# A change to a kernel

A Trainium2 kernel in Tile. Each change is traced through the code before it is run; then its result is given, and at the end why.

## The inputs

From the reference program:

~~~python
D_MODEL = 1024
BATCH = 1
SEQ = 1024
DEPTH = 1
HEAD_DIM = 64
N_Q_HEADS = 8
N_KV_HEADS = 2
Q_REP = N_Q_HEADS // N_KV_HEADS
ATTN_WIDTH = N_Q_HEADS * HEAD_DIM
KV_WIDTH = N_KV_HEADS * HEAD_DIM
WINDOW = 128
ATTN_BLOCK = 128
N_GMLP_GROUPS = 8
GMLP_WIDTH = D_MODEL - ATTN_WIDTH
GMLP_GROUP_DIM = GMLP_WIDTH // N_GMLP_GROUPS
CHUNK = 128
MIX_WIDTH = ATTN_WIDTH + GMLP_WIDTH
IN_WIDTH = ATTN_WIDTH + 2 * KV_WIDTH + 2 * GMLP_WIDTH
N_EXPERTS = 32
TOP_K = 4
D_FF = D_MODEL
SWIGLU_LIMIT = 7.0
SWIGLU_ALPHA = 1.702
MOE_BLOCK = 128
LN_EPS = 1e-5
DEEPNORM_ALPHA = (2.0 * DEPTH) ** 0.25
DEEPNORM_BETA = (8.0 * DEPTH) ** -0.25
NEG_INF = -1e30
kernel_name = "hybrid_swa_sink_gmlp_moe_deepnorm"
~~~

The reference program's inputs, by name, type and shape:

~~~text
x: float32 [1, 1024, 1024]
w_in: float32 [1, 1024, 1792]
b_in: float32 [1, 1792]
sinks: float32 [1, 8]
ln_v_g: float32 [1, 512]
ln_v_b: float32 [1, 512]
w_spatial: float32 [1, 8, 128, 128]
b_spatial: float32 [1, 8, 128]
w_out: float32 [1, 1024, 1024]
b_out: float32 [1, 1024]
ln1_g: float32 [1, 1024]
ln1_b: float32 [1, 1024]
w_router: float32 [1, 1024, 32]
b_router: float32 [1, 32]
w_gate: float32 [1, 32, 1024, 1024]
b_gate: float32 [1, 32, 1024]
w_up: float32 [1, 32, 1024, 1024]
b_up: float32 [1, 32, 1024]
w_down: float32 [1, 32, 1024, 1024]
b_down: float32 [1, 32, 1024]
ln2_g: float32 [1, 1024]
ln2_b: float32 [1, 1024]
~~~

## The kernel

This version passes the check below. Parts that the changes do not touch are left out, as marked.

~~~python
import math
from contextlib import ExitStack
import concourse.bass as bass
import concourse.tile as tile
from concourse import mybir
from concourse._compat import with_exitstack
F32 = mybir.dt.float32
F32R = mybir.dt.float32r
F16 = mybir.dt.float16
I32 = mybir.dt.int32
AF = mybir.ActivationFunctionType
OP = mybir.AluOpType
AX = mybir.AxisListType
PSUM = bass.MemoryType.PSUM
DRAM = bass.MemoryType.DRAM
S, D, NB = 1024, 1024, 8
ALPHA = 2.0 ** 0.25
EPS = 1e-5
NEG = -1e30
SENT = -3.0e38
BIG = 3.0e38
NE = 32
LIMIT = 7.0
# ... lines 24 to 37 stand in the diff
    def __init__(self, tc, ctx, a):
        self.tc, self.nc, self.a = tc, tc.nc, a
        self.base = ctx.enter_context(tc.tile_pool(name="base", bufs=1))
        self.dram = ctx.enter_context(tc.tile_pool(name="dram", bufs=1, space=DRAM))
    def consts(self):
        nc, p, a = self.nc, self.base, self.a
        self.iden = p.tile([128, 128], F32, name="iden")
        self.amask = p.tile([128, 2, 128], F32, name="amask")
        ones = self.amask[:, 0]
        nc.gpsimd.memset(ones, 1.0)
        nc.gpsimd.affine_select(self.iden, ones, pattern=[[-1, 128]], compare_op=OP.is_equal, fill=0.0,
                                base=0, channel_multiplier=1)
        self.i4 = p.tile([128, 32], F32, name="i4")
        nc.gpsimd.tensor_copy(self.i4, self.iden[:, 0:32])
        for g in range(1, 4):
            nc.gpsimd.tensor_add(self.i4, self.i4, self.iden[:, 32 * g:32 * g + 32])
        self.mhalf = p.tile([128, 8], F32, name="mhalf")
        nc.gpsimd.memset(self.mhalf, -0.5)
        self.iden16 = p.tile([128, 128], F16, name="iden16")
        nc.gpsimd.tensor_copy(self.iden16, self.iden)
        self.ones16 = p.tile([128, 128], F16, name="ones16")
        nc.gpsimd.memset(self.ones16, 1.0)
        self.below = p.tile([128, 128], F16, name="below")
        nc.gpsimd.affine_select(self.below, self.ones16, pattern=[[1, 128]], compare_op=OP.is_gt, fill=0.0,
                                base=0, channel_multiplier=-1)
        self.iota1 = p.tile([128, 256], F16, name="iota1")
        nc.gpsimd.iota(self.iota1, pattern=[[1, 256]], base=1, channel_multiplier=0,
                       allow_small_or_imprecise_dtypes=True)
        self.dummy = p.tile([128, 2], F32, name="dummy")
        nc.gpsimd.iota(self.dummy[:, 0:1], pattern=[[1, 1]], base=S, channel_multiplier=1,
                       allow_small_or_imprecise_dtypes=True)
        nc.gpsimd.tensor_scalar(self.dummy[:, 1:2], self.dummy[:, 0:1], -1.0, None, op0=OP.mult)
        self.tri = p.tile([96, 32], F32, name="tri")
        self.ibd = p.tile([96, 96], F32, name="ibd")
        nc.sync.dma_start(self.ibd, a["slots"])
        for g in range(3):
            gs = slice(32 * g, 32 * g + 32)
# ... lines 75 to 81 left out
        self.ecol = p.tile([32, 1], F16, name="ecol")
        nc.gpsimd.iota(self.ecol, pattern=[[1, 1]], base=0, channel_multiplier=1,
                       allow_small_or_imprecise_dtypes=True)
# ... lines 85 to 89 left out
        self.cum = p.tile([128, NB + 1, NE], F16, name="cum")
        nc.gpsimd.memset(self.cum[:, 0], 0.0)
        self.TS = p.tile([96, NB, 128], F16, name="TS")
        self.FH = p.tile([128, NB], F32, name="FH")
        self.htab = self.dram.tile([S + 128, 2 * D], F16, name="htab")
        self.h32 = self.dram.tile([S + 128, D], F32, name="h32")
        self.acc = self.dram.tile([S + 128, D], F32, name="acc")
    def row(self, pool, name, n, eng=None):
        t = pool.tile([128, n], F32, name=name)
        (eng or self.nc.gpsimd).dma_start(t, self.a[name].to_broadcast([128, n]))
        return t
    def mixer(self):
# ... lines 102 to 105 left out
        self.v = keep.tile([128, NB, 128], F32, name="v")
        self.u = keep.tile([128, 4, S], F32, name="u")
        self.g = keep.tile([128, NB, 512], F32, name="g")
        self.stages()
        with ExitStack() as right:
            def pool(n):
                return right.enter_context(tc.tile_pool(name=n, bufs=1, side="right"))
            self.pl = pool("pl")
            with ExitStack() as main:
                self.px, self.pwt = (main.enter_context(tc.tile_pool(name=n, bufs=1, side="right")) for n in ("px", "pwt"))
# ... lines 116 to 124 stand in the diff
        px, pl, pwt, prw, ps = self.px, self.pl, self.pwt, self.prw, self.ps
        nc.gpsimd.memset(self.kbd[0:64, 1], 0.0)
        nc.gpsimd.memset(self.kbd[64:128, 0], 0.0)
        ORD = ["q0", "q1", "k", "g0", "q2", "g1", "q3", "v", "u0", "u1", "u2", "u3"]
        TCOL = {"q0": 0, "q1": 1, "q2": 2, "q3": 3, "k": 4, "v": 5, "u0": 6, "u1": 7, "u2": 8, "u3": 9}
        seq = [(h, pc) for h in range(2) for pc in ORD]
        RW, W, XR, xh, xl = {}, {}, {}, {}, {}
        units = [(i, z) for i, (h, pc) in enumerate(seq) for z in range(1 if pc in TCOL else 2)]
# ... lines 133 to 137 left out
        def split_w(n):
            t = RW.pop(n)
# ... lines 140 to 156 left out
        def t_mm(i):
            h = seq[i][0]
            (wh, wl), = W.pop(i)
            pt = ps.tile([128, 512], F32, name="psp", bufs=2)
# ... lines 161 to 179 left out
                    pv = ps.tile([128, 4, 128], F32, name="pst", bufs=2)
# ... lines 181 to 224 left out
        P = len(ORD)
# ... lines 226 to 304 left out
    def stages(self):
        nc, a, p, ps = self.nc, self.a, self.pk, self.ps
# ... lines 307 to 311 left out
        self.bs = p.tile([128, 4, 128], F32, name="bs")
        P, ST, PT, PS = {}, {}, {}, {}
        MX = self.MX = {}
# ... lines 315 to 356 left out
                    pp = ps.tile([128, 4, 128], F32, name="pst", bufs=2)
# ... lines 358 to 367 left out
            po = PS[b] = ps.tile([128, 4, 128], F32, name="pso", bufs=2)
# ... lines 369 to 374 left out
        def attend_ml(b):
            mh, ml = MX[b]
            nc.vector.tensor_sub(ml[:, 0:4], PS.pop(b), mh[:, 0:4].bitcast(F32))
        def gate(b):
            mh, ml = mixed(b)
            pg = ps.tile([128, 4, 128], F32, name="pso", bufs=2)
# ... lines 381 to 398 left out
        pt = self.pt = self.left.enter_context(tc.tile_pool(name="pt", bufs=1))
        XB = self.XB = {}
# ... lines 401 to 409 left out
    def weights(self):
        nc, a, pb = self.nc, self.a, self.pb1
        woh = self.woh = [pb.tile([128, 8, 512], F32R, name=f"woh{n}") for n in range(2)]
        wol = self.wol = [pb.tile([128, 8, 512], F32R, name=f"wol{n}") for n in range(2)]
        def wo_split(m):
            w = self.wo[m]
            n, cs = m // 4, slice(128 * (m % 4), 128 * (m % 4) + 128)
            nc.scalar.activation(woh[n][:, :, cs], w, AF.Copy)
            nc.vector.tensor_sub(wol[n][:, :, cs], w, woh[n][:, :, cs].bitcast(F32))
            if m < 3:
                self.wo.append(self.wo_piece(m + 5))
        for m in range(4):
            wo_split(m)
        self.turn(1)
        self.gate(1)
        self.gate_cp(1)
        for m in range(4, 8):
            wo_split(m)
            if m == 4:
                self.load_xb(0)
    def blocks(self):
        nc, a = self.nc, self.a
        pb, pt, ps = self.pb, self.pt, self.ps
        XB, MX = self.XB, self.MX
        woh, wol = self.woh, self.wol
        bout = self.row(pb, "b_out", D, nc.sync)
        l1g = self.row(pb, "ln1_g", D)
        l1b = self.row(pb, "ln1_b", D)
# ... lines 438 to 441 left out
        def xb_mul(b):
            nc.scalar.mul(XB[b], XB[b], ALPHA)
        def xb_add(b):
            nc.gpsimd.tensor_add(XB[b], XB[b], bout)
        def out_mm(b, n):
            mh, ml = MX[b]
            po = PO[b, n] = ps.tile([128, 512], F32, name="psp", bufs=2)
            for k in (4, 5, 6, 7, 0, 1, 2, 3):
                nc.tensor.matmul(po, mh[:, k], woh[n][:, k], start=(k == 4), stop=False)
                nc.tensor.matmul(po, ml[:, k], woh[n][:, k], start=False, stop=False)
                nc.tensor.matmul(po, mh[:, k], wol[n][:, k], start=False, stop=(k == 3))
        def out_add(b, n):
            x = XB[b]
            cs = slice(512 * n, 512 * n + 512)
            nc.vector.tensor_add(x[:, cs], PO.pop((b, n)), x[:, cs])
            if n == 0:
                HT[b] = pb.tile([128, 2, 6], F32, name="bn", bufs=2), pb.tile([128, 4], F32, name="mv", bufs=2)
            nc.vector.bn_stats(HT[b][0][:, n], x[:, cs])
            if n:
                self.scale1(*HT[b])
        def norm1(b):
# ... lines 463 to 472 stand in the diff
            nc.scalar.activation(hi[:, 0], h, AF.Copy, scale=HS)
            nc.vector.scalar_tensor_tensor(hi[:, 1], h, HS, hi[:, 0], op0=OP.mult, op1=OP.subtract,
                                           accum_out=self.FH[:, b:b + 1])
            rows = slice(128 * b, 128 * b + 128)
            nc.sync.dma_start(self.htab[rows], hi.rearrange("p a d -> p (a d)"))
            nc.sync.dma_start(self.h32[rows], h)
            ha = pt.tile([128, D], F32, name="t4k", bufs=3)
# ... lines 480 to 486 stand in the diff
                for c in range(4):
                    k = 4 * n + c
                    nc.tensor.transpose(pp[:, c], h[:, 128 * k:128 * k + 128], self.iden)
                nc.scalar.copy(hT[:, 4 * n:4 * n + 4], pp)
        def route2(b):
            hT = H.pop(b)
            pp = PL[b] = ps.tile([128, 512], F32, name="pst", bufs=2)
            for k in range(8):
                gs = slice(32 * (k % 4), 32 * (k % 4) + 32)
                nc.tensor.matmul(pp[gs, :128], wr[:, k], hT[:, k], start=(k < 4), stop=(k >= 4),
                                 tile_position=(0, 32 * (k % 4)))
        def route2b(b):
            lp = pb.tile([128, 128], F32, name="lp", bufs=1)
            nc.vector.tensor_copy(lp, PL[b][:, :128])
            PL[b] = lp
        def route3(b):
            p2 = ps.tile([128, 512], F32, name="psc", bufs=2)
            nc.tensor.matmul(p2[:, :32], PL.pop(b), self.i4, start=True, stop=True)
            lg = self.LG[:, b, 0:NE]
            nc.vector.tensor_add(lg, p2[:, :32], brow)
            t8 = pb.tile([128, 8], F32, name="t8", bufs=2)
            nc.vector.max(t8, lg)
            gt = pb.tile([128, 44], F32, name="gt", bufs=1)
            nc.vector.tensor_scalar(gt[:, 32:33], t8[:, 0:1], -1.0, None, op0=OP.mult)
            nc.scalar.activation(gt[:, 0:32], lg, AF.Exp, bias=gt[:, 32:33])
            nc.scalar.activation(gt[:, 36:40], t8[:, 0:4], AF.Exp, bias=gt[:, 32:33], accum_out=gt[:, 33:34])
            nc.vector.tensor_copy(self.T8[:, b, 0:4], t8[:, 0:4])
            mr = pb.tile([128, 36], F32, name="mr", bufs=2)
            nc.vector.match_replace(out=mr, in_to_replace=self.T8[:, b], in_values=self.LG[:, b], imm_value=BIG)
            mk = self.M[:, b]
            nc.vector.tensor_scalar(mk, mr[:, 0:NE], 1.0e38, None, op0=OP.is_gt)
            nc.vector.tensor_add(self.cum[:, b + 1], self.cum[:, b], mk)
            TK[b] = gt
        def route4(b):
            gt, mk = TK.pop(b), self.M[:, b]
            p3 = ps.tile([128, 512], F32, name="pst", bufs=2)
            nc.tensor.matmul(p3[:, :32], self.below, mk, start=True, stop=False)
            nc.tensor.matmul(p3[:, :32], self.ones16, self.cum[:, b], start=False, stop=True)
            nc.vector.reciprocal(gt[:, 34:35], gt[:, 33:34])
            nc.vector.scalar_tensor_tensor(gt[:, 0:32], gt[:, 0:32], gt[:, 34:35], mk, op0=OP.mult, op1=OP.mult)
            sk = TK[b] = pb.tile([128, 96], F16, name="sk", bufs=2)
            nc.vector.tensor_copy(sk[:, 32:64], gt[:, 0:32])
            nc.vector.tensor_sub(gt[:, 0:32], gt[:, 0:32], sk[:, 32:64])
            nc.vector.tensor_scalar(sk[:, 64:96], gt[:, 0:32], G2S, None, op0=OP.mult)
            nc.vector.scalar_tensor_tensor(sk[:, 0:32], p3[:, :32], 1.0, mk, op0=OP.add, op1=OP.mult)
        def route5(b):
            p4 = ps.tile([128, 1024], F16, name="pst", bufs=2)
            nc.tensor.transpose(p4[:96, :128], TK.pop(b), self.iden16)
            nc.vector.tensor_copy(self.TS[:, b], p4[:96, :128])
# ... lines 536 to 545 stand in the diff
                for c in (0, 1):
                    do(s.scores_max, b + 1, c)
            do(norm1, b - 1)
            if b:
                do(xb_mul, b)
                do(xb_add, b)
                if b > 1:
                    do(s.attend_ml, b)
            do(route5, b - 3)
            do(route2, b - 2)
            if b:
                for c in (2, 3):
                    do(s.scores_mm, b + 1, c)
                for c in (2, 3):
                    do(s.scores_max, b + 1, c)
                do(s.exps, b + 1)
            do(route2b, b - 2)
            do(norm2, b - 1)
            do(out_mm, b, 0)
            do(out_add, b, 0)
            if b:
                do(s.weigh, b + 1)
            do(norm3, b - 1)
            do(route3, b - 2)
            if b:
                do(s.gate, b + 1)
            if b == 0:
                s.attend_mm(1)
                s.attend_ml(1)
            do(out_mm, b, 1)
            if b:
                do(s.turn, b + 1)
                do(s.gate_cp, b + 1)
            do(route1, b - 1)
            do(out_add, b, 1)
# ... lines 581 to 618 stand in the diff
            if s == NE:
                pieces.append((None, 0, 0))
            prev = [("d", s - 2, 0), ("d", s - 2, 1), ("d", s - 1, 0), ("d", s - 1, 1)]
            for t, (j, hf) in enumerate(((s, 0), (s + 1, 0), (s, 1), (s + 1, 1))):
                if s == NE and t == 2:
                    pieces.append((None, 0, 0))
                for pc in (("g", j, hf), ("u", j, hf), prev[t]):
# ... lines 626 to 636 stand in the diff
            E[j] = nc.sync.value_load(src, min_val=0, max_val=NE - 1)
            BI[j] = self.praw.tile([128, 24], F32, name="bi", bufs=6)
            nc.sync.dma_start(BI[j], a["b_e"][bass.ds(E[j], 1)].rearrange("o p c -> p (o c)"))
        src = a["w_" + kind][bass.ds(E[j], 1), hf].rearrange("o p k c -> p (o k) c")
        for z in range(2):
            w = self.RAW[i, z] = self.praw.tile([128, 4, 512], F32, name="raw", bufs=RB)
            nc.sync.dma_start(w, src[:, 4 * z:4 * z + 4])
    def rank(self):
        nc, p, ps = self.nc, self.pm, self.psr
        self.V = p.tile([128, NB, NE, 4], F16, name="V")
        nc.gpsimd.memset(self.V[:, :, :, 1:2], 1.0)
        nc.gpsimd.iota(self.V[:, :, :, 0:1], pattern=[[128, NB], [0, NE], [0, 1]], base=0, channel_multiplier=1,
                       allow_small_or_imprecise_dtypes=True)
        self.PP = p.tile([128, NB, NE], F16, name="PP")
        w = p.tile([96, 8], F32, name="rkw")
        row = p.tile([128, NE], F32, name="crow")
        tot = p.tile([128, 3, NE], F16, name="tot")
        nc.vector.tensor_copy(tot, self.cum[:, NB:NB + 1].to_broadcast([128, 3, NE]))
        pr = ps.tile([128, 512], F32, name="pr", bufs=2)
# ... lines 656 to 662 left out
        eq = p.tile([96, NE], F32, name="eq")
        nc.vector.scalar_tensor_tensor(eq, row[:96], w[:, 0:1], self.tri, op0=OP.is_equal, op1=OP.mult)
        nc.vector.scalar_tensor_tensor(eq, row[:96], w[:, 0:1], eq, op0=OP.is_gt, op1=OP.add,
                                       accum_out=w[:, 1:2])
        perm = p.tile([96, 96], F16, name="perm")
        nc.vector.tensor_scalar(perm, self.ibd, w[:, 1:2], None, op0=OP.is_equal)
        cnt = p.tile([32, 1], F16, name="cnt")
        nc.vector.tensor_copy(cnt, pr[:32, 65:66])
        pe = ps.tile([128, 512], F32, name="pr", bufs=2)
        nc.tensor.matmul(pe[0:1, 0:32], self.ecol, perm[0:32, 0:32], start=True, stop=True)
        nc.tensor.matmul(pe[0:1, 32:64], cnt, perm[0:32, 0:32], start=True, stop=True)
        self.slot_e = p.tile([1, NE], I32, name="slot_e")
# ... lines 675 to 679 left out
        for j in range(NE):
            nc.gpsimd.memset(self.first[:, j:j + 1], float(CAP[j]))
        nc.gpsimd.tensor_sub(self.over[:, 0:NE], self.slot_c, self.first)
        for g in range(2):
            pv = ps.tile([128, 4, 128], F32, name="pv", bufs=2)
            for i in range(4):
                nc.tensor.matmul(pv[:, i, :96], self.TS[:, 4 * g + i], perm, start=True, stop=True)
            nc.vector.tensor_copy(self.PP[:, 4 * g:4 * g + 4], pv[:, :, 0:32])
# ... lines 688 to 701 stand in the diff
            oh = OH.pop(j)
            pt = ps.tile([128, 512], F32, name="pt", bufs=2)
            for i, (o, m) in enumerate(subs(j)):
                p4 = PT[j, o] = pt[:, 4 * i:4 * i + 4]
                for b in range(NB):
# ... lines 707 to 728 stand in the diff
                XT[j] = pm.tile([128, 2, 8, CAP[j]], F16, name=f"xt{j % 2}", bufs=XB)
            x = XG.pop((j, o))
            for z in range(2):
                pt = XP[j, o, z] = ps.tile([128, 8, 128], F16, name="pt", bufs=2)
                for k in range(8):
                    nc.tensor.transpose(pt[:, k, :m], x[:m, z * D + 128 * k:z * D + 128 * k + 128],
# ... lines 735 to 754 stand in the diff
                for wz, xz in ((0, 0), (0, 1), (1, 0)):
                    nc.tensor.matmul(out, w[:, wz, k, 128 * fc:128 * fc + 128], x[:, xz, k], start=(n == 0), stop=(n == 23))
                    n += 1
        def bc(t, c0, nf, n):
            return t[:, c0:c0 + nf, None].to_broadcast([128, nf, n])
        def groups(j):
            nf = 4 if CAP[j] <= 128 else 2
            return [(f, nf) for f in range(0, 4, nf)]
        def multiply(i):
            kind, j, hf = pieces[i]
            n = CAP[j]
            w = W.pop(i)
            x = (HID if kind == "d" else XT)[j]
            for f, nf in groups(j):
                pt = ps.tile([128, 512], F32, name="p" + kind, bufs=2)
                pt = PG[kind, j, hf, f] = pt[:, :nf * n].rearrange("p (f n) -> p f n", n=n)
                for q in range(nf):
# ... lines 772 to 778 stand in the diff
                nc.vector.scalar_tensor_tensor(out, src, 1.0 / (HS * WS), bc(bi, c, nf, n), op0=OP.mult, op1=OP.add)
        def tmp(nm, n, nf):
            return pm.tile([128, 512], F32, name=nm, bufs=2)[:, :nf * n].rearrange("p (f n) -> p f n", n=n)
        def gate1(j, hf, f, nf):
            n, c = CAP[j], 4 * hf + f
            gv = GV[j, c] = tmp("gv", n, nf)
            evac("g", gv, PG.pop(("g", j, hf, f)), BI[j], c, nf, n)
            nc.vector.tensor_scalar(gv, gv, LIMIT, None, op0=OP.min)
        def gate2(j, c):
            nc.scalar.activation(GV[j, c], GV[j, c], AF.Gelu_apprx_sigmoid)
        def glu1(j, hf, f, nf):
            n, c = CAP[j], 4 * hf + f
            if c == 0:
                HID[j] = pm.tile([128, 2, 8, n], F16, name=f"hid{j % 2}", bufs=2)
            uv = UV[j, c] = tmp("uv", n, nf)
            evac("u", uv, PG.pop(("u", j, hf, f)), BI[j], 8 + c, nf, n)
            nc.vector.tensor_scalar(uv, uv, LIMIT, -LIMIT, op0=OP.min, op1=OP.max)
        def glu3(j, c):
            nc.vector.scalar_tensor_tensor(UV[j, c], UV[j, c], 1.0, GV[j, c], op0=OP.add, op1=OP.mult)
# ... lines 798 to 802 left out
        def down(j, hf, f, nf):
            n = CAP[j]
            c = 4 * hf + f
            if c == 0:
                YT[j] = pm.tile([128, 8, n], F32, name="yt", bufs=1)
            nc.vector.scalar_tensor_tensor(YT[j][:, c:c + nf], PG.pop(("d", j, hf, f)), 1.0 / (ZS * WS),
                                           bc(BI[j], 16 + c, nf, n), op0=OP.mult, op1=OP.add)
        YP = {}
        def turn(j, o, m):
            for g in range(2):
                pt = YP[j, o, g] = ps.tile([128, 4, 128], F32, name="pt", bufs=2)
                for i in range(4):
                    nc.tensor.transpose(pt[:m, i], YT[j][:, 4 * g + i, o:o + m], self.iden)
        def combine(j, o, m):
            y = pm.tile([128, D], F32, name="y", bufs=2)
            for g in range(2):
                nc.scalar.activation(y[:m, 512 * g:512 * g + 512], YP.pop((j, o, g))[:m].rearrange("p a b -> p (a b)"),
                                     AF.Copy, scale=GW[j, o][:m])
            nc.gpsimd.indirect_dma_start(out=self.acc, out_offset=bass.IndirectOffsetOnAxis(ap=IDX[j, o][:m], axis=0),
                                         in_=y[:m], in_offset=None, compute_op=OP.add)
        LA, LD = LALD
        n = len(pieces)
# ... lines 825 to 848 stand in the diff
                        fn(*[{"j": j, "hf": hf, "f": f, "nf": nf, "c": 4 * hf + f}[q] for q in x])
            for st in SEQ[kind]:
                if st == "h0" or st == "h1":
                    for x in sp[int(st[1]):int(st[1]) + 1]:
                        hi(*x)
                elif st == "l0" or st == "l1":
                    for x in sp[int(st[1]):int(st[1]) + 1]:
                        lo(*x)
                elif st == "g1":
                    each("g", gate1, "j", "hf", "f", "nf")
                elif st == "g2":
                    each("g", gate2, "j", "c")
                elif st == "u1":
                    each("u", glu1, "j", "hf", "f", "nf")
                elif st == "u3":
                    each("u", glu3, "j", "c")
                elif st == "u4":
                    each("u", glu4, "j", "c", "nf")
                elif st == "u5":
                    each("u", glu5, "j", "c", "nf")
                elif st == "d1":
                    each("d", down, "j", "hf", "f", "nf")
                else:
                    run(i, st)
            if 0 <= i < n and pieces[i][0]:
                multiply(i)
            run(i, "rows_of")
# ... lines 876 to 896 stand in the diff
            most = pm.tile([1, 1], F32, name="most")
            nc.vector.tensor_scalar(self.over[:, NE:], ok[0:1], -1.0, 1.0, op0=OP.mult, op1=OP.add)
            nc.vector.tensor_reduce(most, self.over, axis=AX.X, op=OP.max)
            nc.vector.tensor_scalar(flag[:, 0:1], most, 0.0, None, op0=OP.max)
            nc.vector.tensor_copy(flag[:, 1:2], self.over[:, NE:])
            some = nc.values_load(flag[0:1, 0:1], min_val=0, max_val=S)
        with tc.If(some > 0):
            with tc.tile_pool(name="rq", bufs=1) as p, tc.tile_pool(name="psq2", bufs=1, space=PSUM) as ps:
                allr = nc.values_load(flag[0:1, 1:2], min_val=0, max_val=1)
                first = p.tile([128, NE], F32, name="firsts")
                for j in range(NE):
                    nc.vector.memset(first[:, j:j + 1], float(CAP[j]))
                nc.vector.tensor_scalar(first, first, ok, None, op0=OP.mult)
                rest = p.tile([1, NE], F32, name="rest")
                nc.vector.tensor_sub(rest, self.slot_c, first[0:1])
                nblk = p.tile([1, NE], I32, name="nblk")
# ... lines 913 to 925 left out
                with tc.For_i(0, NE, 1) as j:
# ... lines 927 to 930 left out
                    at = p.tile([128, 1], F32, name="at")
# ... lines 932 to 943 left out
        nc.vector.tensor_scalar(at, at, 128.0, None, op0=OP.add)
        oh = p.tile([128, NB, 128], F16, name="oh")
        for b in range(NB):
            nc.vector.tensor_scalar(oh[:, b], io, pj[:, b:b + 1], None, op0=OP.is_equal)
        pt = ps.tile([128, 512], F32, name="pa", bufs=1)
# ... lines 949 to 952 left out
        ix = p.tile([128, 1], I32, name="ix")
        nc.vector.scalar_tensor_tensor(t[:, 0:1], t[:, 1:2], self.dummy[:, 1:2], t[:, 0:1], op0=OP.mult, op1=OP.add)
        nc.vector.tensor_scalar(ix, t[:, 0:1], self.dummy[:, 0:1], None, op0=OP.add)
        gw = p.tile([128, 1], F32, name="gw")
        nc.vector.scalar_tensor_tensor(gw, t[:, 3:4], 1.0 / G2S, t[:, 2:3], op0=OP.mult, op1=OP.add)
        x = p.tile([128, D], F32, name="xr")
        nc.gpsimd.indirect_dma_start(out=x, out_offset=None, in_=self.h32,
                                     in_offset=bass.IndirectOffsetOnAxis(ap=ix, axis=0))
# ... lines 961 to 996 left out
        nc.vector.tensor_scalar(y, y, gw, None, op0=OP.mult)
        nc.gpsimd.indirect_dma_start(out=self.acc, out_offset=bass.IndirectOffsetOnAxis(ap=ix, axis=0),
                                     in_=y.rearrange("p a b -> p (a b)"), in_offset=None, compute_op=OP.add)
    BY_DVE = (6, 7)
    def final(self):
# ... lines 1002 to 1004 left out
        mv = p.tile([128, 4, NB], F32, name="mv")
# ... lines 1006 to 1013 left out
        def scale(b):
# ... lines 1015 to 1023 left out
        def add(b):
            if b not in self.BY_DVE:
                nc.gpsimd.tensor_add(x[b], x[b], self.l2b)
            nc.sync.dma_start(a["out"][128 * b:128 * b + 128], x[b])
# ... lines 1028 to 1033 left out
    def scale1(self, st, mv):
        nc = self.nc
        nc.vector.bn_aggr(mv[:, 0:2], st)
        nc.vector.tensor_scalar(mv[:, 1:2], mv[:, 1:2], EPS, None, op0=OP.add)
        nc.gpsimd.tensor_tensor(mv[:, 2:3], mv[:, 1:2], self.mhalf[:, 0:1], op=OP.pow)
    def scale2(self, mv):
        self.nc.vector.tensor_scalar(mv[:, 3:4], mv[:, 0:1], mv[:, 2:3], -1.0, op0=OP.mult, op1=OP.mult)
    def run(self):
        tc = self.tc
        with tc.manual_schedule():
            self.consts()
            self.plan()
            self.held = ExitStack()
            self.keep = self.held.enter_context(tc.tile_pool(name="keep", bufs=1, side="right"))
            with ExitStack() as self.left:
                self.pk = self.left.enter_context(tc.tile_pool(name="pk", bufs=1))
                self.ps = self.left.enter_context(tc.tile_pool(name="psx", bufs=1, space=PSUM))
                self.mixer()
            with tc.tile_pool(name="pm", bufs=1) as self.pm:
                with tc.tile_pool(name="psr", bufs=1, space=PSUM) as self.psr:
                    self.rank()
                self.l2g = self.pm.tile([128, D], F32, name="l2g")
                self.l2b = self.pm.tile([128, D], F32, name="l2b")
                with tc.tile_pool(name="pw", bufs=1) as self.pw, tc.tile_pool(name="psm", bufs=1, space=PSUM) as self.psm:
                    self.moe()
                self.held.close()
                with tc.tile_pool(name="pf", bufs=1) as self.pf:
                    self.final()
                    self.rescue()
@with_exitstack
def hybrid_layer(ctx, tc, a):
    Layer(tc, ctx, a).run()
def lay(x, w_in, b_in, sinks, ln_v_g, ln_v_b, w_spatial, b_spatial, w_out, b_out, ln1_g, ln1_b, w_router, b_router, w_gate, b_gate,
# ... lines 1067 to 1091 left out
    bias = np.stack([b_gate[0], b_up[0], b_down[0]], 1).reshape(NE, 24, 128)
# ... lines 1093 to 1111 left out
~~~

## The check

Each version is built for the chip and then run in the instruction-level simulator with its race detector on. The run must end, and the outputs must be finite and agree with the reference within bounds. A version can fail by a data race, a semaphore race, a deadlock, NaN or inf, wrong values, a read of memory that it has not written, or a refusal by the build. The simulator fills memory that was never written with NaN and refuses most reads of bytes that still belong to an earlier tile. Tile gives a tile its slot at its first write; tiles of one tag take their slots in the order in which the code first writes them, while other ready work may be reordered; a deadlock over slots is found when the kernel is built. The race detector takes semaphore waits and drains, with what follows from them, as order. Queue order serves between TensorE's matmuls and transposes, except in the row-tile case below; on another engine it does not order a compute instruction's write after an earlier compute instruction's read, whatever the distance. It also counts as data races, when nothing orders them, two engines on one PSUM bank and 32-partition quadrant, reads included; two matmuls from different row tiles of one tiling mode into one bank and quadrant; and two Pool instructions in which different Q7 cores both read or both write the same 16 partitions, the cores being counted from each operand's start partition. A wait on an engine's compute instruction covers its earlier compute instructions. Most reads of SBUF or PSUM bytes last written under another tensor's name are refused, padding included.

## Change 1, to the kernel above

~~~diff
--- before.py
+++ after.py
@@ -24,14 +24,15 @@
 HS, WS, ZS = 2.0 ** 4, 2.0 ** 10, 2.0 ** 8
 G2S = 2.0 ** 11
 CAP = [256, 244, 216, 204, 192, 186, 180, 172, 164, 160, 154, 150, 148, 144, 140, 136,
-       132, 130, 126, 124, 120, 118, 114, 110, 106, 104, 102, 98, 96, 92, 88, 80]
+       132, 130, 126, 124, 120, 118, 114, 110, 106, 104, 102, 98, 96, 92, 94, 84]
 XB, WB, RB, GB, LALD = 1, 3, 6, 4, (2, 4)
-EVA, IXP = "g", 1
-EX = ["combine", "xcopy", "onehot", "gather"]
-SEQ = {"g": ["g1", "h0", "g2", "h1", "l0", "l1"] + EX, "u": ["u1", "h0", "h1", "u3", "l0", "u4", "l1", "u5"] + EX,
-       "d": ["d1", "h0", "h1", "l0", "l1"] + EX, None: ["h0", "h1", "l0", "l1"] + EX}
-PAIRS = [0, 8, 7, 9, 6, 10, 5, 11, 4, 12, 3, 13, 2, 14, 1, 15]
-ORDER = [r for i in PAIRS for r in (i, NE - 1 - i)]
+EX = ["onehot", "gather"]
+SEQ = {"g": ["g1", "combine", "xcopy", "h0", "g2", "h1", "l0", "l1"] + EX,
+       "u": ["u1", "combine", "xcopy", "h0", "h1", "u3", "l0", "u4", "l1", "u5"] + EX,
+       "d": ["d1", "combine", "xcopy", "h0", "h1", "l0", "l1"] + EX,
+       None: ["combine", "xcopy", "h0", "h1", "l0", "l1"] + EX}
+PAIRS = [14, 0, 13, 1, 12, 2, 11, 3, 10, 4, 9, 5, 8, 6, 7]
+ORDER = [31, 30] + [r for i in PAIRS for r in (i, 29 - i)]
 CAP = [CAP[r] for r in ORDER]
 NFL = NE * 12
 class Layer:
@@ -116,9 +117,10 @@
                 raw = ExitStack()
                 self.prw = raw.enter_context(tc.tile_pool(name="prw", bufs=1, side="right"))
                 self.project(raw)
-            self.pb1 = self.left.enter_context(tc.tile_pool(name="pb1", bufs=1))
-            self.weights()
         self.pb = self.left.enter_context(tc.tile_pool(name="pb", bufs=1))
+        self.out = ExitStack()
+        self.pb1 = self.out.enter_context(tc.tile_pool(name="pb1", bufs=1))
+        self.weights()
         self.blocks()
     def project(self, raw):
         tc, nc, a = self.tc, self.nc, self.a
@@ -463,10 +465,22 @@
             x = XB[b]
             st, mv = HT.pop(b)
             self.scale2(mv)
-            nc.scalar.activation(x, x, AF.Identity, scale=mv[:, 2:3], bias=mv[:, 3:4])
-            nc.gpsimd.tensor_mul(x, x, l1g)
+            if b < NB - 1:
+                nc.scalar.activation(x, x, AF.Identity, scale=mv[:, 2:3], bias=mv[:, 3:4])
+                nc.gpsimd.tensor_mul(x, x, l1g)
+                return
+            for n in range(2):
+                cs = slice(512 * n, 512 * n + 512)
+                nc.scalar.activation(x[:, cs], x[:, cs], AF.Identity, scale=mv[:, 2:3], bias=mv[:, 3:4])
         def norm2(b):
-            nc.vector.tensor_add(XB[b], XB[b], l1b)
+            x = XB[b]
+            if b < NB - 1:
+                nc.vector.tensor_add(x, x, l1b)
+                return
+            for n in range(2):
+                cs = slice(512 * n, 512 * n + 512)
+                nc.vector.tensor_mul(x[:, cs], x[:, cs], l1g[:, cs])
+                nc.vector.tensor_add(x[:, cs], x[:, cs], l1b[:, cs])
         def norm3(b):
             h = XB[b]
             hi = pt.tile([128, 2, D], F16, name="t4k", bufs=3)
@@ -480,7 +494,7 @@
             nc.gpsimd.tensor_scalar(ha, h, ALPHA, None, op0=OP.mult)
             nc.sync.dma_start(self.acc[rows], ha)
         def route1(b):
-            h = XB.pop(b)
+            h = XB[b]
             hT = H[b] = pt.tile([128, 8, 128], F32, name="t4k", bufs=3)
             for n in range(2):
                 pp = ps.tile([128, 4, 128], F32, name="psc", bufs=2)
@@ -536,10 +550,10 @@
         s = self
         xb_mul(0)
         xb_add(0)
-        for b in range(NB + 3):
-            def do(f, blk, *x):
-                if 0 <= blk < NB:
-                    f(blk, *x)
+        def do(f, blk, *x):
+            if 0 <= blk < NB:
+                f(blk, *x)
+        for b in range(NB - 1):
             if b:
                 for c in (0, 1):
                     do(s.scores_mm, b + 1, c)
@@ -581,38 +595,150 @@
             if b:
                 do(s.attend_mm, b + 1)
             do(route4, b - 2)
-            if b == NB - 2:
-                self.held.close()
-                self.praw = self.held.enter_context(self.tc.tile_pool(name="praw", bufs=1, side="right"))
-            if b == NB - 1:
-                self.choose(NB - 2)
             do(s.load_xb, b + 1)
+        b = NB - 1
+        self.held.close()
+        self.praw = self.held.enter_context(self.tc.tile_pool(name="praw", bufs=1, side="right"))
+        self.choose(b - 2)
+        norm1(b - 1)
+        xb_mul(b)
+        xb_add(b)
+        s.attend_ml(b)
+        route5(b - 3)
+        route2(b - 2)
+        self.chosen()
+        for i in range(3):
+            self.load(i)
+        route2b(b - 2)
+        norm2(b - 1)
+        out_mm(b, 0)
+        out_add(b, 0)
+        self.ahead(0, b - 2)
+        route1(b - 1)
+        norm3(b - 1)
+        route3(b - 2)
+        out_mm(b, 1)
+        self.out.close()
+        self.pr2 = self.held.enter_context(self.tc.tile_pool(name="pr2", bufs=1, side="right"))
+        route2(b - 1)
+        out_add(b, 1)
+        route2b(b - 1)
+        route4(b - 2)
+        self.hi(0, 0)
+        norm1(b)
+        route3(b - 1)
+        norm2(b)
+        route1(b)
+        self.lo(0, 0)
+        route5(b - 2)
+        route4(b - 1)
+        route2(b)
+        route5(b - 1)
+        self.ahead(b - 2, b)
+        norm3(b)
+        route2b(b)
+        route3(b)
+        self.hi(0, 1)
+        route4(b)
+        route5(b)
+        self.ahead(b, b + 1)
+        self.first_rows()
+        self.lo(0, 1)
+        for z in range(2):
+            self.hi(1, z)
     def choose(self, b):
+        nc, p, ps = self.nc, self.praw, self.ps
+        part = p.tile([128, 3, NE], F16, name="part")
+        nc.vector.tensor_copy(part, self.cum[:, b:b + 1].to_broadcast([128, 3, NE]))
+        w = self.chw = p.tile([96, 4], F32, name="chw")
+        row = p.tile([96, NE], F32, name="chr")
+        pr = ps.tile([128, 512], F32, name="pst", bufs=2)
+        nc.tensor.matmul(pr[:96, :NE], self.ones16[:, :96], part[:, 0], start=True, stop=True)
+        nc.tensor.matmul(pr[:96, 64:65], part.rearrange("p a e -> p (a e)"), self.ones16[:, 0:1], start=True, stop=True)
+        nc.vector.tensor_copy(row, pr[:96, :NE])
+        nc.vector.tensor_copy(w[:, 0:1], pr[:96, 64:65])
+        eq = p.tile([96, NE], F32, name="cheq")
+        nc.vector.scalar_tensor_tensor(eq, row, w[:, 0:1], self.tri, op0=OP.is_equal, op1=OP.mult)
+        nc.vector.scalar_tensor_tensor(eq, row, w[:, 0:1], eq, op0=OP.is_gt, op1=OP.add, accum_out=w[:, 1:2])
+        sel = self.sel = p.tile([96, 3, 2], F16, name="chs")
+        nc.gpsimd.memset(sel, 0.0)
+        for g in range(3):
+            gs = slice(32 * g, 32 * g + 32)
+            for i in range(2):
+                nc.vector.tensor_scalar(sel[gs, g, i:i + 1], w[gs, 1:2], NE - 1.0 - i, None, op0=OP.is_equal)
+    def chosen(self):
         nc, p, ps = self.nc, self.base, self.ps
-        part = self.cum[:, b]
-        w = self.pk.tile([32, 4], F32, name="chw")
-        row = self.pk.tile([32, NE], F32, name="chr")
-        pr = ps.tile([128, 512], F32, name="pst", bufs=2)
-        nc.tensor.matmul(pr[:32, :NE], self.ones16[:, :32], part, start=True, stop=True)
-        nc.tensor.matmul(pr[:32, 64:65], part, self.ones16[:, 0:1], start=True, stop=True)
-        nc.vector.tensor_copy(row, pr[:32, :NE])
-        nc.vector.tensor_copy(w[:, 0:1], pr[:32, 64:65])
-        eq = self.pk.tile([32, NE], F32, name="cheq")
-        nc.vector.scalar_tensor_tensor(eq, row, w[:, 0:1], self.tri[:32], op0=OP.is_equal, op1=OP.mult)
-        nc.vector.scalar_tensor_tensor(eq, row, w[:, 0:1], eq, op0=OP.is_gt, op1=OP.add, accum_out=w[:, 1:2])
-        sel = self.pk.tile([32, 2], F16, name="chs")
-        nc.vector.tensor_scalar(sel[:, 0:1], w[:, 1:2], 0.0, None, op0=OP.is_equal)
-        nc.vector.tensor_scalar(sel[:, 1:2], w[:, 1:2], NE - 1.0, None, op0=OP.is_equal)
+        w, sel = self.chw, self.sel
         pe = ps.tile([128, 512], F32, name="pst", bufs=2)
-        nc.tensor.matmul(pe[0:1, 0:2], self.ecol, sel, start=True, stop=True)
+        nc.tensor.matmul(pe[0:1, 0:2], self.ecol, sel[:32, 0], start=True, stop=True)
         self.early = p.tile([1, 2], I32, name="early")
         nc.vector.tensor_copy(self.early, pe[0:1, 0:2])
-        nc.vector.tensor_sub(w[:, 2:3], sel[:, 0:1], sel[:, 1:2])
+        nc.vector.scalar_tensor_tensor(w[:32, 2:3], sel[:32, 0, 0:1], 2.0, sel[:32, 0, 1:2], op0=OP.mult, op1=OP.add)
         self.bump = p.tile([32, 3, NE], F16, name="bump")
         for g in range(3):
-            nc.vector.tensor_scalar(self.bump[:, g], self.iden[:32, :NE], w[:, 2:3], 2048.0, op0=OP.mult, op1=OP.mult)
-        for i in range(3):
-            self.load(i)
+            nc.vector.tensor_scalar(self.bump[:, g], self.iden[:32, :NE], w[:32, 2:3], -2048.0, op0=OP.mult, op1=OP.mult)
+        p = self.praw
+        self.VE = p.tile([128, NB, 2, 4], F16, name="VE")
+        nc.gpsimd.memset(self.VE[:, :, :, 1:2], 1.0)
+        nc.gpsimd.iota(self.VE[:, :, :, 0:1], pattern=[[128, NB], [0, 2], [0, 1]], base=0, channel_multiplier=1,
+                       allow_small_or_imprecise_dtypes=True)
+        self.PE = p.tile([128, NB, 2], F16, name="PE")
+        self.OHE = p.tile([128, NB, CAP[0] + CAP[1]], F16, name="oh", bufs=1)
+        self.FL = p.tile([128, NFL], F32, name="FL")
+        self.nfl = 0
+        self.W, self.IDX, self.GW, self.XG = {}, {}, {}, {}
+    def ahead(self, b0, b1):
+        nc, n = self.nc, b1 - b0
+        pv = self.ps.tile([128, 4, 128], F32, name="pso", bufs=2)
+        for i in range(n):
+            nc.tensor.matmul(pv[:, i // 4, 8 * (i % 4):8 * (i % 4) + 6], self.TS[:, b0 + i],
+                             self.sel.rearrange("p a e -> p (a e)"), start=True, stop=True)
+        for i in range(0, n, 4):
+            m = min(4, n - i)
+            v = pv[:, i // 4, :8 * m].rearrange("p (b q) -> p b q", q=8)
+            bs = slice(b0 + i, b0 + i + m)
+            nc.vector.tensor_copy(self.PE[:, bs], v[:, :, 0:2])
+            for k in range(2):
+                nc.scalar.copy(self.VE[:, bs, :, 2 + k], v[:, :, 2 + 2 * k:4 + 2 * k])
+        c = 0
+        for j in range(2):
+            nc.vector.tensor_tensor(self.OHE[:, b0:b1, c:c + CAP[j]], self.iota1[:, None, :CAP[j]].to_broadcast([128, n, CAP[j]]),
+                                    self.PE[:, b0:b1, j:j + 1].to_broadcast([128, n, CAP[j]]), op=OP.is_equal)
+            c += CAP[j]
+    def first_rows(self):
+        nc = self.nc
+        pt = self.ps.tile([128, 512], F32, name="pso", bufs=2)
+        c = 0
+        for j in range(2):
+            n = CAP[j]
+            for b in range(NB):
+                nc.tensor.matmul(pt[:n, 4 * j:4 * j + 4], self.OHE[:, b, c:c + n], self.VE[:, b, j], start=(b == 0), stop=(b == NB - 1))
+            c += n
+        for j in range(2):
+            self.index(j, 0, CAP[j], pt[:CAP[j], 4 * j:4 * j + 4], nc.vector)
+            self.gather(j, 0, CAP[j])
+    def index(self, j, o, m, src, v):
+        nc, p = self.nc, self.praw
+        t = p.tile([128, 4], F32, name="ixf", bufs=4)
+        (nc.scalar.copy if v is nc.gpsimd else v.tensor_copy)(t[:m], src)
+        ix = self.IDX[j, o] = p.tile([128, 1], I32, name="ix", bufs=16)
+        v.tensor_scalar(t[:m, 0:1], t[:m, 1:2], self.dummy[:m, 1:2], t[:m, 0:1], op0=OP.mult, op1=OP.add)
+        v.tensor_scalar(ix[:m], t[:m, 0:1], self.dummy[:m, 0:1], None, op0=OP.add)
+        gw = self.GW[j, o] = p.tile([128, 1], F32, name="gw", bufs=16)
+        v.tensor_scalar(gw[:m], t[:m, 3:4], 1.0 / G2S, t[:m, 2:3], op0=OP.mult, op1=OP.add)
+    def gather(self, j, o, m):
+        x = self.XG[j, o] = self.pr2.tile([128, 2 * D], F16, name="xg", bufs=GB)
+        self.nc.gpsimd.indirect_dma_start(out=x[:m], out_offset=None, in_=self.htab,
+                                          in_offset=bass.IndirectOffsetOnAxis(ap=self.IDX[j, o][:m], axis=0))
+    def hi(self, i, z):
+        if z == 0:
+            self.W[i] = self.pr2.tile([128, 2, 8, 512], F16, name="wsp", bufs=WB)
+        self.nc.scalar.activation(self.W[i][:, 0, 4 * z:4 * z + 4], self.RAW[i, z], AF.Copy, scale=WS)
+    def lo(self, i, z):
+        t = self.W[i][:, :, 4 * z:4 * z + 4]
+        self.nc.vector.scalar_tensor_tensor(t[:, 1], self.RAW.pop((i, z)), WS, t[:, 0], op0=OP.mult, op1=OP.subtract,
+                                            accum_out=self.FL[:, self.nfl:self.nfl + 1])
+        self.nfl += 1
     def plan(self):
         pieces, at = self.pieces, self.at = [], {}
         for s in range(0, NE + 2, 2):
@@ -626,11 +752,12 @@
                     if 0 <= pc[1] < NE:
                         at[pc] = len(pieces)
                         pieces.append(pc)
-        self.E, self.BI, self.RAW = {}, {}, {}
+        self.E, self.BI, self.RAW, self.done = {}, {}, {}, set()
     def load(self, i):
         nc, a, E, BI = self.nc, self.a, self.E, self.BI
-        if (i, 0) in self.RAW or not 0 <= i < len(self.pieces) or self.pieces[i][0] is None:
+        if i in self.done or not 0 <= i < len(self.pieces) or self.pieces[i][0] is None:
             return
+        self.done.add(i)
         kind, j, hf = self.pieces[i]
         if j not in E:
             src = self.early[0:1, j:j + 1] if j < 2 else self.slot_e[0:1, j:j + 1]
@@ -688,14 +815,15 @@
             for i in range(2):
                 nc.vector.tensor_copy(self.V[:, 4 * g:4 * g + 4, :, 2 + i], pv[:, :, 32 + 32 * i:64 + 32 * i])
     def moe(self):
-        tc, nc, a, pm, ps = self.tc, self.nc, self.a, self.pw, self.psm
-        IDX, GW, XG, XT, HID, YT = {}, {}, {}, {}, {}, {}
+        tc, nc, a, pm, ps, pmm = self.tc, self.nc, self.a, self.pw, self.psm, self.pm
+        IDX, GW, XG, W = self.IDX, self.GW, self.XG, self.W
+        XT, HID, YT = {}, {}, {}
         def subs(j):
             n = CAP[j]
             return [(0, min(n, 128))] + ([(128, n - 128)] if n > 128 else [])
         def onehot(j):
             n = CAP[j]
-            oh = OH[j] = pm.tile([128, NB, n], F16, name="oh", bufs=1)
+            oh = OH[j] = self.praw.tile([128, NB, n], F16, name="oh", bufs=1)
             nc.vector.tensor_tensor(oh, self.iota1[:, None, :n].to_broadcast([128, NB, n]),
                                     self.PP[:, :, j:j + 1].to_broadcast([128, NB, n]), op=OP.is_equal)
         def rows_of(j):
@@ -707,22 +835,10 @@
                     nc.tensor.matmul(p4[:m], oh[:, b, o:o + m], self.V[:, b, j], start=(b == 0), stop=(b == NB - 1))
         def index(j):
             for o, m in subs(j):
-                t = pm.tile([128, 4], F32, name="ixf", bufs=4)
-                v = nc.gpsimd if IXP else nc.vector
-                if IXP:
-                    nc.scalar.copy(t[:m], PT.pop((j, o))[:m])
-                else:
-                    nc.vector.tensor_copy(t[:m], PT.pop((j, o))[:m])
-                ix = IDX[j, o] = pm.tile([128, 1], I32, name="ix", bufs=16)
-                v.tensor_scalar(t[:m, 0:1], t[:m, 1:2], self.dummy[:m, 1:2], t[:m, 0:1], op0=OP.mult, op1=OP.add)
-                v.tensor_scalar(ix[:m], t[:m, 0:1], self.dummy[:m, 0:1], None, op0=OP.add)
-                gw = GW[j, o] = pm.tile([128, 1], F32, name="gw", bufs=16)
-                v.tensor_scalar(gw[:m], t[:m, 3:4], 1.0 / G2S, t[:m, 2:3], op0=OP.mult, op1=OP.add)
+                self.index(j, o, m, PT.pop((j, o))[:m], nc.gpsimd)
         def gather(j):
             for o, m in subs(j):
-                x = XG[j, o] = pm.tile([128, 2 * D], F16, name="xg", bufs=GB)
-                nc.gpsimd.indirect_dma_start(out=x[:m], out_offset=None, in_=self.htab,
-                                             in_offset=bass.IndirectOffsetOnAxis(ap=IDX[j, o][:m], axis=0))
+                self.gather(j, o, m)
         XP = {}
         def xpose(j, o, m):
             if o == 0:
@@ -735,20 +851,9 @@
                                         self.iden16[:m, :m])
         def xcopy(j, o, m):
             for z in range(2):
-                nc.scalar.copy(XT[j][:, z, :, o:o + m], XP.pop((j, o, z))[:, :, :m])
-        pieces, at, RAW, BI, load = self.pieces, self.at, self.RAW, self.BI, self.load
-        W, OH, PT, PG = {}, {}, {}, {}
-        nfl = [0]
-        self.FL = self.pm.tile([128, NFL], F32, name="FL")
-        def hi(i, z):
-            if z == 0:
-                W[i] = pm.tile([128, 2, 8, 512], F16, name="wsp", bufs=WB)
-            nc.scalar.activation(W[i][:, 0, 4 * z:4 * z + 4], RAW[i, z], AF.Copy, scale=WS)
-        def lo(i, z):
-            t = W[i][:, :, 4 * z:4 * z + 4]
-            nc.vector.scalar_tensor_tensor(t[:, 1], RAW.pop((i, z)), WS, t[:, 0], op0=OP.mult, op1=OP.subtract,
-                                           accum_out=self.FL[:, nfl[0]:nfl[0] + 1])
-            nfl[0] += 1
+                (nc.vector.tensor_copy if j == 0 and z else nc.scalar.copy)(XT[j][:, z, :, o:o + m], XP.pop((j, o, z))[:, :, :m])
+        pieces, at, BI, load, hi, lo = self.pieces, self.at, self.BI, self.load, self.hi, self.lo
+        OH, PT, PG = {}, {}, {}
         def mm(out, w, x, fc):
             n = 0
             for k in range(8):
@@ -772,7 +877,7 @@
                     mm(pt[:, q], w, x, f + q)
         GV, UV = {}, {}
         def evac(k, out, src, bi, c, nf, n):
-            if k in EVA:
+            if k == "g":
                 for q in range(nf):
                     nc.scalar.activation(out[:, q], src[:, q], AF.Identity, scale=1.0 / (HS * WS), bias=bi[:, c + q:c + q + 1])
             else:
@@ -825,24 +930,23 @@
         ev = {}
         for j in range(NE):
             t = at["g", j, 0]
-            for k, (f, d) in enumerate(((onehot, 11), (rows_of, 10), (index, 9), (gather, 8))):
-                ev.setdefault((max(t - d, -6 + k), f.__name__), []).append((f, (j,)))
+            t0 = 3 * j - 9
+            for k, (f, d) in enumerate(((onehot, 11), (rows_of, 10), (index, 9), (gather, 8)) if j > 1 else ()):
+                ev.setdefault((max(t - d, t0 + k), f.__name__), []).append((f, (j,)))
             for q, (o, m) in enumerate(subs(j)):
                 for f in (xpose, xcopy):
-                    ev.setdefault((max(t - 3 + q, -2 + q), f.__name__), []).append((f, (j, o, m)))
+                    ev.setdefault((max(t - 3 + q, q - 2 if j == 0 else 1), f.__name__), []).append((f, (j, o, m)))
                 for f in (turn, combine):
                     ev.setdefault((at["d", j, 1] + 2 + q, f.__name__), []).append((f, (j, o, m)))
         def run(i, *names):
             for nm in names:
                 for f, x in ev.pop((i, nm), []):
                     f(*x)
-        for i in range(LD):
-            load(i)
-        for i in range(-6, n + 4):
+        for i in range(-4, n + 4):
             run(i, "index", "turn", "xpose")
             kind, j, hf = pieces[i - 1] if 0 < i <= n else (None, 0, 0)
             gr = groups(j)
-            sp = [(i + LA, z) for z in range(2)] if 0 <= i + LA < n and pieces[i + LA][0] else []
+            sp = [(i + LA, z) for z in range(2)] if 1 < i + LA < n and pieces[i + LA][0] else []
             def each(k, fn, *x):
                 if kind == k:
                     for f, nf in gr:
@@ -876,21 +980,21 @@
             if i == n - LD - 1:
                 nc.sync.dma_start(self.l2g, a["ln2_g"].to_broadcast([128, D]))
                 nc.sync.dma_start(self.l2b, a["ln2_b"].to_broadcast([128, D]))
-            if i >= 0:
-                load(i + LD)
+            load(i + LD)
+            if i == n - 1:
+                bad = pmm.tile([128, NFL + NB], F32, name="bad")
+                nc.vector.tensor_scalar(bad[:, :NFL], self.FL, 0.0, 0.0, op0=OP.mult, op1=OP.not_equal)
+                nc.vector.tensor_scalar(bad[:, NFL:], self.FH, 0.0, 0.0, op0=OP.mult, op1=OP.not_equal)
+                self.bs = pmm.tile([128, 1], F32, name="bads")
+                nc.vector.tensor_reduce(self.bs, bad, axis=AX.X, op=OP.max)
         assert not ev
     def rescue(self):
         tc, nc, a, pm = self.tc, self.nc, self.a, self.pm
         with tc.tile_pool(name="psq", bufs=1, space=PSUM) as ps:
-            bad = pm.tile([128, NFL + NB], F32, name="bad")
-            nc.vector.tensor_scalar(bad[:, :NFL], self.FL, 0.0, 0.0, op0=OP.mult, op1=OP.not_equal)
-            nc.vector.tensor_scalar(bad[:, NFL:], self.FH, 0.0, 0.0, op0=OP.mult, op1=OP.not_equal)
-            bs = pm.tile([128, 1], F32, name="bads")
-            nc.vector.tensor_reduce(bs, bad, axis=AX.X, op=OP.max)
             on = pm.tile([128, 128], F32, name="onesf")
             nc.gpsimd.memset(on, 1.0)
             pt = ps.tile([128, 512], F32, name="pa", bufs=1)
-            nc.tensor.matmul(pt[:, 0:1], on, bs, start=True, stop=True)
+            nc.tensor.matmul(pt[:, 0:1], on, self.bs, start=True, stop=True)
             ok = pm.tile([128, 1], F32, name="okf")
             nc.vector.tensor_scalar(ok, pt[:, 0:1], 0.5, None, op0=OP.is_lt)
             flag = pm.tile([1, 4], I32, name="flag")
~~~

### Trace

1. Diff in order.
 - Constants: CAP's last two ranks become 94 and 84. EVA and IXP go, and SEQ, PAIRS and ORDER are rewritten.
 - mixer: pb is opened before pb1, which now has its own stack `self.out`. `weights()` moves out of the `right` block.
 - norm1/norm2: the last block works in halves and its multiply moves to VectorE. route1 keeps XB.
 - blocks: the loop stops at NB-2. A straight tail adds choose, chosen, ahead, first_rows, hi and lo, and pr2 is opened.
 - choose/chosen: now 96 partitions; they create sel, VE, PE, OHE and FL.
 - New methods: ahead, first_rows, index, gather, hi, lo.
 - plan/load: a `done` set.
 - moe: uses the shared dictionaries; event times are clamped, the loop starts at -4, and `sp` has a new lower bound.
 - rescue: the FL test moves to i == n-1 in moe.

2. Ordering constants. PAIRS has 15 entries, 0 to 14 each once, and 29-i covers 15 to 29. With 31 and 30 in front, all 32 ranks occur once. CAP[0] = 84 (rank 31) and CAP[1] = 94 (rank 30). In choose, i = 0 selects rank NE-1 = 31 and i = 1 selects rank 30, which agrees. The bump is 2·sel0 + sel1 times -2048, giving -4096 and -2048, so the two chosen experts stay last in the order 31, 30. The slots agree with rank().

3. Does choose write all of sel before it is read? `nc.gpsimd.memset(sel, 0.0)` covers [96,3,2]. The VectorE writes then take partitions 0, 32 and 64 as starts, on diagonal entries, with the inputs `w[gs, 1:2]` at the same starts. chosen reads `sel[:32, 0]` against ecol [32,1]: K = 32, output [1,2]. Tile orders the memset before both. Closed.

4. PSUM in ahead. ahead(0, 5) has n = 5: i = 0..3 write columns 0..29 of pv[:,0], and i = 4 writes pv[:,1,0:6]. All lie in one 2 KiB bank, each with start=True and nothing accumulating. By the Trainium skill's page on PSUM, `first_mm` clears bits and leaves data, so the earlier products stay. The copies read m = 4, then m = 1, through views of width 8; columns 6 and 7 are not read (0:2, 2:4, 4:6). VectorE and ScalarE both read this bank, and the language's same-bank tracking within one tensor serialises them. ahead(5, 7) and ahead(7, 8) have n = 2 and 1. Blocks 0..7 of PE, VE and OHE are thus covered, and TS[b] is written by route5(b) before each: route5(4) precedes ahead(0,5), 5 and 6 precede ahead(5,7), 7 precedes ahead(7,8). Closed.

5. first_rows. Block b multiplies OHE[:, b, c:c+n] by VE[:, b, j] into pt[:84, 0:4], then pt[:94, 4:8]. The j = 0 accumulation ends before j = 1 starts, so the second start cannot break a partial sum. index gets VectorE and reads PSUM there; no Pool instruction reads PSUM. In moe, index passes gpsimd and the PSUM copy goes through ScalarE. Closed.

6. Slots of "t4k", three of them. Take hT5 in A, then route1(6) writes hT6, say in B. norm3(6) would take C for hi and A for ha; A needs route2(5), issued earlier. If route1(7) takes B, it does so after route2(6), also issued earlier. norm3(7) would then take C and A, whose readers are norm3(6)'s DMAs and, for hi, its `scalar_tensor_tensor`. No cycle appears.

7. weights() now runs after pl is closed. Where `wo_piece` allocates is left out, so nothing follows from that. woh and wol are last read by out_mm(7, 1), directly before `self.out.close()`; pr2 opened there waits for those readers through tile releases. The space total cannot be formed from the printed lines.

8. Raw weights. blocks loads pieces 0, 1 and 2: six raw tiles, RB = 6. In moe, i = -4, -3 and -2 call load(0), load(1), load(2), which `self.done` skips. i = -1 loads piece 3, reusing piece 0's slots after lo(0, 0) and lo(0, 1). i = 0 loads piece 4 over piece 1's slots. The readers of piece 1 need counting.

9. Question: is each piece split into both halves exactly once? hi writes `W[i][:, 0, ...]` and lo writes `t[:, 1]`.
 - Piece 0: hi(0,0), lo(0,0), hi(0,1), lo(0,1), all in blocks.
 - Piece 1: blocks ends with `for z in range(2): self.hi(1, z)`. No lo(1, z) is printed in blocks.
 - moe: `sp = [(i + LA, z) ...] if 1 < i + LA < n`, with LA = 2. At i = -1, i + LA = 1 and 1 < 1 is false, so sp is empty. At i = 0, sp holds piece 2, for which both hi and lo run. At the last trips sp ends at piece n-1.
 Thus lo(1, 0) and lo(1, 1) would have to be elsewhere. hi and lo were local functions of moe before, so unchanged left-out lines of rank or project cannot call them. In the diff, lo is invoked only as `self.lo(0, z)` and by the "l0"/"l1" stages over sp. The old condition `0 <= i + LA` had included piece 1.

10. Consequence. Piece 1 in plan: for s = 0, t = 0, the order is ("g",0,0), ("u",0,0), with ("d",-2,0) dropped, so piece 1 is ("u",0,0), a real piece. At i = 1 `multiply(1)` pops W[1] and mm runs (wz, xz) = (0,0), (0,1), (1,0). The third reads `w[:, 1, k, ...]`, the low half of this "wsp" tile. It is the second tile of the tag with WB = 3, so it has a slot no earlier wsp tile filled. pr2 has just been opened, so those bytes hold what an earlier pool's tile left or were never written. Nothing writes them under this name.

11. A second reader of the same gap: nfl counts 2 per piece. 192 real pieces give NFL = 384, but only 191 are split low, so FL columns 382 and 383 stay unwritten. `bad[:, :NFL]` reads them at i == n-1, long after multiply(1).

12. Remaining moe places. XT for j = 0 uses xpose at max(0-3, -2) = -2, inside the loop from -4. For j = 2, onehot is at or after 3·2-9 = -3, also inside. self.bs is in pm, which outlives held, and is read in rescue. These close.

13. Weighing. The orders in steps 4 to 6 hold. The missing low half of piece 1 does not depend on the schedule: TensorE reads unwritten or foreign bytes in the second expert matmul piece. The forecast is that the build completes and the simulator refuses that read, with a space refusal as the lesser possibility because that sum is not visible.

Verdict before the run: it reads memory that it has not written, or goes out of bounds (chance of passing: 4 in 100).

### Result

The version read memory that it had not written, or went out of bounds.

~~~text
RuntimeError: Attempt to read data for sbuf tensor wsp_3458 (id: 382) accessed memory that's potentially conflicting with
  - wol0_1672 (line 415, id: 195)
~~~

## Trying a fix

Steps 9 and 10 found this. `wsp_3458` is likely `W[1]`; its low half, never filled because `lo(1, z)` is missing, still belongs to `wol0_1672`. The repair must supply both calls, beside `self.hi(1, z)`, which also fills the two columns of step 11.

~~~diff
--- before.py
+++ after.py
@@ -647,4 +647,5 @@
         for z in range(2):
             self.hi(1, z)
+            self.lo(1, z)
     def choose(self, b):
         nc, p, ps = self.nc, self.praw, self.ps
~~~

Each `lo(1, z)` follows the `hi(1, z)` whose output it subtracts, and fills the half that `multiply(1)` reads. Its raw tiles were loaded in `blocks` and are reused by piece 4 only in `moe` at i = 0. The split count becomes 192 pieces times 2, equal to NFL = 384. No tile is added. What remains is a later race or read that the first refusal hid, chiefly around the moved pools and the left-out lines. Chance of passing: 85 in 100.

The patched version passed the check.

The pass confirms that the missing `lo(1, z)` was the fault and that no second fault that the check can see was hidden behind it; the patched version was not run on a chip. It cures the fault: the low half is written before `multiply(1)` reads it, and nothing of the change is given up. The two calls could also stand later, anywhere before `moe` begins, since piece 1's raw tiles are not reused until then.

## Why change 1 failed

The deciding rule is the check's: most reads of bytes that still belong to an earlier tile are refused, this one among them. Before the change the bound `0 <= i + LA < n` protected these lines, since the trip i = -1 ran both `hi` and `lo` for piece 1. A chip would be harmed: the matmul would add a product with leftover `wol0` bits in place of the low weights (not run).

The trace in hindsight. The forecast was right. Step 9 decided it, by pairing each `hi` with its `lo` and testing `1 < i + LA` at i = -1; step 10 named the reader. Step 11's second gap is closed in the patched version, where the added calls bring the count of written FL columns to 384. Step 7 rested on left-out lines for `wo_piece` and left the space total open. Since the failing version reached a simulated read, the build did find space and no slot deadlock, which agrees with step 6.

To carry over. When a prologue takes over the first trips of a pipelined loop, list for each piece every stage that the raised lower bound drops, and match each to a call in the prologue. Here `hi` and `lo` of one tile had to be counted separately.
